# A change to a kernel

A Trainium2 kernel in Tile for eight cores. Each change is traced through the code before it is run; then its result is given, and at the end why.

## The inputs

From the reference program:

~~~python
D_MODEL = 1024
BATCH = 1
SEQ = 1024
DEPTH = 2
D_MIX = D_MODEL
DN_HEADS = 4
DN_HEAD_DIM = 128
DN_WIDTH = DN_HEADS * DN_HEAD_DIM
DN_CONV = 4
CHUNK = 64
SC_WIDTH = D_MIX - DN_WIDTH
SC_GROUPS = 4
SC_GROUP_DIM = SC_WIDTH // SC_GROUPS
SC_CONV = 3
D_FF = ((8 * D_MODEL + 3 * 256 - 1) // (3 * 256)) * 256
W_IN_COLS = 4 * DN_WIDTH + 2 * DN_HEADS + 3 * SC_WIDTH
EPS = 1e-6
kernel_name = 'hybrid_gdn_shortconv_swiglu'
_drawn_inputs = setup_float32
def setup_float32(seed: int = 0) -> dict:
    key = jax.random.key(0)
    ks = jax.random.split(key, 16)
    f32 = jnp.float32
    def nrm(k, shape, scale):
        return jax.random.normal(k, shape, f32) * scale
    def gain(k, shape):
        return 1.0 + 0.02 * jax.random.normal(k, shape, f32)
    x = nrm(ks[0], (BATCH, SEQ, D_MODEL), 1.0)
    norm1_g = gain(ks[1], (DEPTH, D_MODEL))
    w_in = nrm(ks[2], (DEPTH, D_MODEL, W_IN_COLS), D_MODEL ** -0.5)
    dn_conv_w = nrm(ks[3], (DEPTH, DN_CONV, 3 * DN_WIDTH), DN_CONV ** -0.5)
    dn_a_log = jnp.log(jax.random.uniform(ks[4], (DEPTH, DN_HEADS), f32, 1.0, 16.0))
    dt = jnp.exp(jax.random.uniform(ks[5], (DEPTH, DN_HEADS), f32, math.log(1e-3), math.log(1e-1)))
    dn_dt_bias = dt + jnp.log(-jnp.expm1(-dt))
    dn_norm_g = gain(ks[6], (DEPTH, DN_HEAD_DIM))
    sc_conv_w = nrm(ks[7], (DEPTH, SC_CONV, SC_WIDTH), SC_CONV ** -0.5)
    sc_norm_g = gain(ks[8], (DEPTH, SC_WIDTH))
    w_out = nrm(ks[9], (DEPTH, D_MIX, D_MODEL), D_MIX ** -0.5)
    norm2_g = gain(ks[10], (DEPTH, D_MODEL))
    ffn_w_gate = nrm(ks[11], (DEPTH, D_MODEL, D_FF), D_MODEL ** -0.5)
    ffn_w_up = nrm(ks[12], (DEPTH, D_MODEL, D_FF), D_MODEL ** -0.5)
    ffn_w_down = nrm(ks[13], (DEPTH, D_FF, D_MODEL), D_FF ** -0.5)
    final_norm_g = gain(ks[14], (D_MODEL,))
    return {'x': x, 'norm1_g': norm1_g, 'w_in': w_in, 'dn_conv_w': dn_conv_w,
            'dn_a_log': dn_a_log, 'dn_dt_bias': dn_dt_bias, 'dn_norm_g': dn_norm_g,
            'sc_conv_w': sc_conv_w, 'sc_norm_g': sc_norm_g, 'w_out': w_out,
            'norm2_g': norm2_g, 'ffn_w_gate': ffn_w_gate, 'ffn_w_up': ffn_w_up,
            'ffn_w_down': ffn_w_down, 'final_norm_g': final_norm_g}
def setup_float32(seed=0):
    import zlib
    import numpy as np
    out = dict(_drawn_inputs(seed))
    spreads = {}
    factors = {'dn_norm_g': 5.197, 'sc_norm_g': 3.296, 'norm2_g': 3.07, 'final_norm_g': 2.871}
    for name, (base, spread) in spreads.items():
        noise = np.random.default_rng([zlib.crc32(name.encode()), seed]).standard_normal(out[name].shape)
        drawn = base * np.exp(spread * noise) if base else spread * noise
        out[name] = __import__('jax').numpy.asarray(drawn.astype(out[name].dtype))
    for name, factor in factors.items():
        out[name] = (out[name] * factor).astype(out[name].dtype)
    return out
def setup_inputs():
    return {k: jnp.asarray(v).astype(jnp.bfloat16) for k, v in setup_float32(0).items()}
~~~

## The kernel

This version passes the check below. Parts that the changes do not touch are left out, as marked.

~~~python
import contextlib
import math
import concourse.bass as bass
from concourse import mybir
from concourse.libnrt import PhysicalAddress, get_dma_mask_from_physical, logical_to_physical_core_id
G8 = [list(range(8))]
AF = mybir.ActivationFunctionType
ALU = mybir.AluOpType
F32 = mybir.dt.float32
BF = mybir.dt.bfloat16
EPS = 1e-6
ET = mybir.EngineType
def input_shard_spec():
    h4 = ("core_a", "core_b")
    a8 = ("core_a", "core_b", "hbm")
    return {
        "dn_a_log": (None, h4),
        "dn_dt_bias": (None, h4),
        "sc_conv_w": (None, None, h4),
        "sc_norm_g": (None, h4),
        "ffn_w_gate": (None, None, a8),
        "ffn_w_up": (None, None, a8),
        "ffn_w_down": (None, a8, None),
    }
T_K, T_Q, T_V, T_Z, T_GC, T_HV, T_GB = range(7)
FT = [(0, 128), (128, 128), (256, 96)]
def kernel(tc, ins, outs):
# ... lines 28 to 42 left out
    ):
        order.enter_context(tc.manual_schedule(engines={ET.PE, ET.Activation, ET.DVE, ET.Pool, ET.SP}))
        def ps(dtype=F32, cols=512, name="ps"):
            return pp.tile([128, cols], dtype, tag="ps", name=name)
        c_one = cp.tile([128, 1], F32, name="c_one")
        dve.memset(c_one[:], 1.0)
        warm = cp.tile([128, 1], F32, name="warm")
        act.activation(warm[:], c_one[:], AF.Exp)
        x_bf = wp.tile([128, 1024], BF, name="x_bf", tag="xbf")
        parn = [cp.tile([128, 128], BF, name=f"parn{i}") for i in range(2)]
        dve.memset(parn[0][:], 0.0)
        dve.memset(parn[1][:], 0.0)
        par = cp.tile([128, 128], BF, name="par")
# ... lines 56 to 61 left out
        hs = cp.tile([128, 4], BF, name="hs")
        def load_params():
            h_pl = nc.gpsimd.partition_id() // 2
            pool.dma_start(out=par[0:24, :], in_=ins["dn_conv_w"][:, :, :].rearrange("l t (j w) -> (l t j) w", j=3)[:, bass.ds(h_pl * 128, 128)])
            pool.dma_start(out=par[24:30, :], in_=ins["sc_conv_w"][:, :, :].rearrange("l t c -> (l t) c"))
            pool.dma_start(out=par[30:32, :], in_=ins["dn_norm_g"][:, :])
            pool.dma_start(out=par[32:34, :], in_=ins["sc_norm_g"][:, :])
            pool.dma_start(out=hs[:, 0:2], in_=ins["dn_a_log"][:, :].flatten().unsqueeze(0).to_broadcast([128, 2]))
            pool.dma_start(out=hs[:, 2:4], in_=ins["dn_dt_bias"][:, :].flatten().unsqueeze(0).to_broadcast([128, 2]))
            pool.dma_start(out=parn[1][16:32, :], in_=ins["norm2_g"][:, :].rearrange("l (k c) -> (l k) c", c=128))
            pool.dma_start(out=parn[1][32:40, :], in_=ins["final_norm_g"][:].rearrange("(k c) -> k c", c=128))
        offs = {T_K: 512, T_Q: 0, T_V: 1024, T_Z: 1536, T_GB: 2056, T_GC: 2568, T_HV: 3080}
        wab8 = [cp.tile([128, 8, 8], BF, name=f"wab8_{l}") for l in range(2)]
        def load_wab(l):
            nc.sync.dma_start(out=wab8[l][:], in_=ins["w_in"][l, :, 2048:2056].rearrange("(k p) c -> p k c", p=128))
        load_wab(0)
        def hold(t, src):
            if src is not None:
                nc.sync.dma_start(out=t, in_=src)
        def load_win(l, t, lo, hi):
            for i in range(lo, hi):
                nc.sync.dma_start(
                    out=t[:, :, i, :],
                    in_=ins["w_in"][l, :, bass.ds(h_sp * 128 + offs[i], 128)].rearrange("(k p) c -> p k c", p=128),
                )
        def win_tile(l):
            return cp.tile([128, 8, 7, 128], BF, name=f"win_{l}", tag="win")
        win = win_tile(0)
        load_win(0, win, 0, 3)
        def load_wout(l, after):
            t = cp.tile([128, 8, 1024], BF, name=f"wout_{l}", tag="wout")
            hold(t[0:1, 0, 0:1], after)
            nc.sync.dma_start(out=t[:], in_=ins["w_out"][l].rearrange("(k p) c -> p k c", p=128))
            return t
        def load_wgu(l, after):
            r = []
            for nm in ("gate", "up"):
                t = cp.tile([128, 8, 352], BF, name=f"w{nm}_{l}", tag="w" + nm)
                hold(t[0:1, 0, 0:1], after)
                nc.sync.dma_start(out=t[:], in_=ins["ffn_w_" + nm][l].rearrange("(k p) c -> p k c", p=128))
                r.append(t)
            return r
        def load_wd(l, after):
            t = cp.tile([128, 3, 1024], BF, name=f"wd_{l}", tag="wd")
            for m, (o, n) in enumerate(FT):
                hold(t[0:1, m, 0:1], after)
                nc.sync.dma_start(out=t[0:n, m, :], in_=ins["ffn_w_down"][l, o : o + n, :])
            return t
        def tri(name, op, base, cm, step, fill, on, dtype):
            t = cp.tile([128, 128], dtype, name=name)
            pool.memset(t[:], on)
            pool.affine_select(out=t[:], in_=t[:], pattern=[[step, 128]], compare_op=op, fill=fill,
                               base=base, channel_multiplier=cm)
            return t
        ident = tri("ident", ALU.is_equal, 0, 1, -1, 0.0, 1.0, BF)
        load_params()
        wab0 = [cp.tile([128, 8, 128], BF, name=f"wab_{l}") for l in range(2)]
        ones = cp.tile([128, 128], BF, name="ones")
        dve.memset(ones[:], 1.0)
        onesm = cp.tile([128, 128], BF, name="onesm")
        dve.memset(onesm[:], 1.0 / 128)
        onese = cp.tile([128, 128], BF, name="onese")
        dve.memset(onese[:], EPS * 128)
        onef = cp.tile([128, 128], F32, name="onef")
        dve.memset(onef[:], 1.0)
        mhalf = cp.tile([128, 4], F32, name="mhalf")
        dve.memset(mhalf[:], -0.5)
        c_eps = cp.tile([128, 1], F32, name="c_eps")
        dve.memset(c_eps[:], EPS)
        c_oeps = cp.tile([128, 1], F32, name="c_oeps")
        dve.memset(c_oeps[:], EPS * 128 * EPS)
        par8 = cp.tile([128, 4, 2], F32, name="par8")
        dve.memset(par8[:, :, 0:1], 1.0)
        dve.memset(par8[:, :, 1:2], 0.0)
        first_half = cp.tile([128, 1], F32, name="first_half")
        dve.tensor_copy(first_half[:], par8[:].rearrange("p a b -> p (a b)")[:, bass.ds(pid_v, 1)])
        identF = cp.tile([128, 128], F32, name="identF")
        dve.tensor_copy(identF[:], ident[:])
        def per_g(shape, name):
            return [cp.tile(shape, BF, name=f"{name}{g}") for g in range(2)]
# ... lines 142 to 145 left out
        ysend = [cp.tile([128, 8, 8, 64], BF, name="ysend")] * 2
        yrecv = [cp.tile([128, 8, 8, 64], BF, name="yrecv")] * 2
        s_all = []
        for l in range(2):
            s_all.append(cp.tile([128, 9, 128], BF, name=f"s_all{l}"))
        osend = cp.tile([128, 2, 8, 64], BF, name="osend")
        orecv = cp.tile([128, 2, 8, 64], BF, name="orecv")
        for g in range(2):
            pool.memset(own8[g][:, :, :, 0:3], 0.0)
        def norm_sq(g):
            sq = rp.tile([128, 512], BF, name="sq", tag="sq")
            act.activation(sq[:], x[:, g].rearrange("p k t -> p (k t)"), AF.Square)
            return sq
        def norm_gain(g, col):
            xg = rp.tile([128, 8, 64], F32, name="xg", tag="xg")
            pool.tensor_tensor(xg[:], x[:, g], ncol[:, col : col + 8].unsqueeze(2).to_broadcast([128, 8, 64]), ALU.mult)
            return xg
        def norm_rows(sq):
            p = ps(cols=8, name="msc")
            for k in range(8):
                pe.matmul(p[0:64, 0:1], sq[:, 64 * k : 64 * k + 64], ones[:, 0:1], start=(k == 0), stop=(k == 7))
            m = rp.tile([64, 1], F32, name="ms", tag="ms")
            dve.tensor_scalar(m[:], p[0:64, 0:1], 1.0 / 1024, EPS, ALU.mult, ALU.add)
            return m
        def norm_dg(m):
            r = rp.tile([64, 1], F32, name="rstd", tag="rstd")
            pool.tensor_tensor(r[:], m[:], mhalf[0:64, 0:1], ALU.pow)
            dg = rp.tile([64, 64], F32, name="dg", tag="dg")
            dve.tensor_scalar_mul(dg[:], identF[0:64, 0:64], r[:])
            return dg
        def norm_bc(dg):
            rb = ps(cols=64, name="rb")
            pe.matmul(rb[:], onef[0:64, :], dg[:], start=True, stop=True)
            return rb[:]
        def norm_lnexp(sq):
            p = ps(cols=64, name="msb")
            for k in range(8):
                pe.matmul(p[:], ones[:], sq[:, 64 * k : 64 * k + 64], start=(k == 0), stop=(k == 7))
            r = rp.tile([128, 64], F32, name="nrs", tag="nrs")
            act.activation(r[:], p[:], AF.Abs_reciprocal_sqrt, scale=1.0 / 1024, bias=c_eps[:])
            return r[:]
        def bck(rb, lo, hi, n=8):
            return rb[:, lo:hi].unsqueeze(1).to_broadcast([128, n, hi - lo])
        def cpy(p, o, i):
            if p == 0:
                dve.tensor_copy(o, i)
            else:
                act.activation(o, i, AF.Copy)
        def prep_mix(g, xg, rb):
            ov = own8[g][:].rearrange("p (h s) k c -> p s h k c", s=2)
            for s in range(2):
                dve.tensor_tensor(ov[:, s, 0, :, 3:35], xg[:, :, 32 * s : 32 * s + 32], bck(rb, 32 * s, 32 * s + 32), ALU.mult)
            if g == 1:
                dve.tensor_copy(ov[:, 1, 0, :, 0:3], ov[:, 0, 0, :, 32:35])
            for hh in range(1, 4):
                cpy(hh == 2, own8[g][:, 2 * hh : 2 * hh + 2], own8[g][:, 0:2])
        def a2a(cc, sem, dst, src, pat):
            inc = cc.remote_dma_broadcast_einops(dst, src, remote_sem=cc.sems[sem], rearrange=pat)
            cc.wait_inc(cc.sems[sem], inc, acquire=[dst])
        def send_own(cc, sem, g):
            a2a(cc, sem, hT1[g][:], own8[g][:], "R p S k f -> S p R k f")
        def send_mix(g, xg, rb):
            prep_mix(g, xg, rb)
            with tc.collective(replica_groups=G8, shared_outs=[hT1[g][:]], sems=1) as cc:
                send_own(cc, 0, g)
        for l in range(2):
            dve.memset(wab0[l][:], 0.0)
        x = cp.tile([128, 2, 8, 64], F32, name="x")
        sq_t = wp.tile([128, 1024], BF, name="sq_t", tag="lg")
        ss = wp.tile([128, 1], F32, name="ss")
        act.activation(sq_t[:], x_bf[:], AF.Square, accum_out=ss[:])
        pcol = cp.tile([128, 34], F32, name="pcol")
        ncol = cp.tile([128, 40], F32, name="ncol")
        for i in range(2):
# ... lines 220 to 223 left out
            dve.tensor_copy(x[:, 0, 4 * i : 4 * i + 4, :], pv[:, :, 0, :])
            act.activation(x[:, 1, 4 * i : 4 * i + 4, :], pv[:, :, 1, :], AF.Copy)
        parT_ps = ps(BF, 128, "parT_ps")
        pe.transpose(parT_ps[:], parn[0][:], ident[:])
# ... lines 228 to 230 left out
        dg0 = wp.tile([128, 128], F32, name="dg0")
# ... lines 232 to 247 left out
        def make_wab(l):
            t = wab0[l]
            for j in range(2):
                dve.tensor_copy(t[:, :, j : j + 1], wab8[l][:, :, bass.ds(h_v + 4 * j, 1)])
            wab.append(t)
        def make_diag(l):
            t = cp.tile([128, 15, 128], BF, name=f"diag_{l}")
            for j in range(15):
                col = 12 * l + 3 * (j % 4) + (1, 0, 2)[j // 4] if j < 12 else 24 + 3 * l + j - 12
                dve.tensor_scalar(t[:, j, :], ident[:], pcol[:, col : col + 1], 0.5 if j < 12 else 1.0, ALU.mult, ALU.mult)
            diag.append(t)
# ... lines 259 to 263 left out
        hsf = cp.tile([128, 4], F32, name="hsf")
        dve.tensor_copy(hsf[:], hs[:])
        nega = cp.tile([128, 2], F32, name="nega")
        act.activation(nega[:], hsf[:, 0:2], AF.Exp)
        dve.tensor_scalar_mul(nega[:], nega[:], -1.0)
        halfg = cp.tile([128, 2], F32, name="halfg")
# ... lines 270 to 276 left out
        bdm = cp.tile([128, 128], BF, name="bdm")
# ... lines 278 to 282 left out
        obm = cp.tile([128, 128], BF, name="obm")
        dve.tensor_tensor(obm[:], SLb[:], bdm[:], ALU.subtract)
        def cs(c):
            return slice(128 * c, 128 * c + 128)
        def bcm(t, n):
            return t[:].unsqueeze(1).to_broadcast([128, n, 128])
        def c4(ap, n=4):
            return ap.rearrange("p (a b) -> p a b", a=n)
        class Mixer:
            def __init__(self, l, W):
                self.l, self.W = l, W
                self.bufs = {i: wp.tile([128, 515], BF, name=f"pb{i}", tag=f"pb{i}") for i in (T_K, T_Q, T_V, T_GC)}
                self.cv = wp.tile([128, 515], BF, name="cv", tag="cv")
                self.gbt = wp.tile([128, 512], BF, name="gbt", tag="gbt")
                self.zs = wp.tile([128, 512], BF, name="zs", tag="zs")
                self.abrow = [wp.tile([128, 256], F32, name=f"abrow{g}", tag=f"dargT_{g}") for g in range(2)]
                self.so = {i: [wp.tile([128, 256], BF, name=f"so{i}_{p}", tag=f"so{i}_{p}") for p in range(2)] for i in (T_K, T_Q, T_V)}
                self.yb = [wp.tile([128, 256], BF, name=f"yb{p}", tag=f"yb{p}") for p in range(2)]
                self.p = {}
            def mm(self, i, g, k0=0, k1=8):
                if k0 == 0:
                    self.p[i] = ps(name=f"proj{i}")
                p = self.p[i]
                for k in range(k0, k1):
                    lhs = wab[self.l][:, k, :] if i == 9 else self.W[:, k, i, :]
                    pe.matmul(p[:, 0:256].rearrange("p (r t) -> p r t", r=8), lhs, hT1[g][:, :, k, 3:35],
                              start=(k == 0), stop=(k == 7))
            def halos(self, tiles):
                self.h = ps(cols=32, name="halo")
                for n, i in enumerate(tiles):
                    for k in range(8):
                        pe.matmul(self.h[:, 4 * n : 4 * n + 3], self.W[:, k, i, :], hT1[1][:, 7, k, 0:3], start=(k == 0), stop=(k == 7))
                bufs = self.bufs
                for n, i in enumerate(tiles):
                    if i in bufs:
                        dve.tensor_copy(bufs[i][:, 0:3], self.h[:, 4 * n : 4 * n + 3])
                    else:
                        dve.tensor_tensor(self.cv[:, 0:3], self.h[:, 4 * n : 4 * n + 3], bufs[T_GC][:, 0:3], ALU.mult)
            def evac(self, i, g):
                bufs, p = self.bufs, self.p[i]
                sl = slice(256 * g, 256 * g + 256)
                bl = slice(3 + 256 * g, 259 + 256 * g)
                if i in (T_K, T_V):
                    dve.tensor_copy(bufs[i][:, bl], p[:, 0:256])
                elif i in (T_Q, T_GC):
                    act.activation(bufs[i][:, bl], p[:, 0:256], AF.Copy)
                elif i == T_HV:
                    dve.tensor_tensor(self.cv[:, bl], p[:, 0:256], bufs[T_GC][:, bl], ALU.mult)
                elif i == T_GB:
                    act.activation(self.gbt[:, sl], p[:, 0:256], AF.Copy)
                elif i == T_Z:
                    zt = rp.tile([128, 256], F32, name="zt", tag="zt")
                    act.activation(zt[:], p[:, 0:256], AF.Tanh, scale=0.5)
                    dve.scalar_tensor_tensor(self.zs[:, sl], zt[:], 1.0, p[:, 0:256], ALU.add, ALU.mult)
                elif i == 9:
                    cpy(g, self.abrow[g][:], p[:, 0:256])
            def proj(self, i, g):
                self.mm(i, g)
                self.evac(i, g)
            def conv(self, buf, off, taps, d0, p, lo, hi):
                c = ps(cols=256, name="conv")
                for j in range(taps):
                    b = off + j + 256 * p
                    pe.matmul(c[:, lo:hi], diag[self.l][:, d0 + j, :], buf[:, b + lo : b + hi], start=(j == 0), stop=(j == taps - 1))
                return c
            def silu(self, i, p, lo=0, hi=256):
                d0 = {T_K: 0, T_Q: 4, T_V: 8}[i]
                c = self.conv(self.bufs[i], 0, 4, d0, p, lo, hi)
                th = rp.tile([128, 256], F32, name="th", tag="th")
                act.activation(th[:, lo:hi], c[:, lo:hi], AF.Tanh)
                dve.scalar_tensor_tensor(self.so[i][p][:, lo:hi], th[:, lo:hi], 1.0, c[:, lo:hi], ALU.add, ALU.mult)
            def silu3(self, i):
                d0 = {T_K: 0, T_Q: 4, T_V: 8}[i]
                c = self.conv(self.bufs[i], 0, 4, d0, 0, 0, 3)
                m = rp.tile([128, 3], F32, name="m3", tag="m3")
                dve.tensor_scalar_max(m[:], c[:, 0:3], -40.0)
                act.activation(m[:], m[:], AF.Exp, scale=-2.0)
                act.activation(m[:], m[:], AF.Ln, bias=c_one[:])
                act.activation(m[:], m[:], AF.Exp, scale=-1.0)
                dve.scalar_tensor_tensor(self.so[i][0][:, 0:3], c[:, 0:3], 2.0, m[:], ALU.mult, ALU.mult)
            def short(self, p, lo=0, hi=256):
                c = self.conv(self.cv, 1, 3, 12, p, lo, hi)
                dve.tensor_tensor(self.yb[p][:, lo:hi], c[:, lo:hi], self.gbt[:, 256 * p + lo : 256 * p + hi], ALU.mult)
        def keep_warm(n):
            if n == 0:
                return
            p = ps(name="warmp")
            for i in range(n):
                pe.matmul(p[:], ident[:], diag[0][:, 0:4, :].rearrange("p a b -> p (a b)"), start=True, stop=True)
        order.close()
        order.enter_context(tc.manual_schedule(engines={ET.PE, ET.Activation, ET.DVE, ET.SP}))
        class Scal:
            def __init__(self, l, p):
                self.l, self.p = l, p
                def t(nm, n=2):
                    return wp.tile([128, n], F32, name=f"{nm}_{p}", tag=f"{nm}_{p}")
                self.av, self.aab, self.ae, self.g = t("av"), t("aab"), t("ae"), t("g")
                self.bcl, self.beta, self.rk2, self.rk, self.sV, self.sK, self.sA = (
                    t("bcl"), t("beta"), t("rk2"), t("rk"), t("sV"), t("sK"), t("sA"))
                self.cum, self.ecol, self.ssk = t("cum"), t("ecol", 6), t("ssk")
                def m(nm, dt=BF):
                    return wp.tile([128, 256], dt, name=f"{nm}_{p}", tag=f"{nm}_{p}")
                self.Dec, self.DecT, self.ecum = m("Dec"), m("DecT"), m("ecum")
                self.darg, self.dargT, self.cumr = m("darg", F32), m("dargT", F32), m("cumr", F32)
            def cols(self, abrow):
                self.abp = ps(cols=4, name="abp")
                for c in range(2):
                    pe.matmul(self.abp[:, 2 * c : 2 * c + 2], abrow[:, cs(c)], identF[:, 0:2], start=True, stop=True)
            def logs(self):
                a2 = self.abp[:].rearrange("p (a b) -> p a b", b=2)
                l = self.l
                dve.tensor_scalar_add(self.av[:], a2[:, :, 1], hsf[:, 2 + l : 3 + l])
                dve.scalar_tensor_tensor(self.aab[:], self.av[:], -1.0, self.av[:], ALU.mult, ALU.min)
                dve.tensor_scalar_max(self.bcl[:], a2[:, :, 0], -80.0)
                act.activation(self.ae[:], self.aab[:], AF.Exp)
                act.activation(self.ae[:], self.ae[:], AF.Ln, bias=c_one[:])
                act.activation(self.bcl[:], self.bcl[:], AF.Exp, scale=-1.0)
            def logs2(self):
                l = self.l
                dve.scalar_tensor_tensor(self.g[:], self.av[:], 0.0, self.ae[:], ALU.max, ALU.add)
                dve.tensor_scalar_mul(self.g[:], self.g[:], nega[:, l : l + 1])
                dve.tensor_scalar_add(self.bcl[:], self.bcl[:], 1.0)
                dve.reciprocal(self.beta[:], self.bcl[:])
            def cums(self):
                self.cps = ps(cols=8, name="cps")
                g = self.g
                pe.matmul(self.cps[:, 0:2], Uf[:], g[:], start=True, stop=True)
                pe.matmul(self.cps[:, 2:4], onef[:], g[:], start=True, stop=True)
                pe.matmul(self.cps[:, 4:6], SLf[:], g[:], start=True, stop=True)
                self.cump = ps(cols=256, name="cump")
                for c in range(2):
                    pe.matmul(self.cump[:, cs(c)], g[:, c : c + 1].to_broadcast([128, 128]), Uf[:], start=True, stop=True)
                dve.tensor_copy(self.cum[:], self.cps[:, 0:2])
                for c in range(2):
                    dve.tensor_scalar(self.darg[:, cs(c)], self.cump[:, cs(c)], self.cum[:, c : c + 1], 0.0, ALU.subtract, ALU.max)
            def decays(self):
                act.activation(self.ecol[:], self.cps[:, 0:6], AF.Exp)
                act.activation(self.Dec[:], self.darg[:], AF.Exp, scale=-1.0)
                act.activation(self.cumr[:], self.cump[:], AF.Copy)
            def decays2(self):
                for c in range(2):
                    pool.tensor_scalar(self.dargT[:, cs(c)], self.cumr[:, cs(c)], self.cum[:, c : c + 1], 0.0, ALU.subtract, ALU.min)
            def decays3(self):
                act.activation(self.ecum[:], self.cumr[:], AF.Exp)
                act.activation(self.DecT[:], self.dargT[:], AF.Exp)
                pool.affine_select(out=c4(self.DecT[:], 2), in_=c4(self.DecT[:], 2), pattern=[[0, 2], [1, 128]], compare_op=ALU.is_ge,
                                   fill=0.0, base=0, channel_multiplier=-1)
            def knorm(self, cks):
                dve.tensor_scalar_add(self.ssk[:], cks, EPS)
                dve.reciprocal(self.rk2[:], self.ssk[:])
                dve.scalar_tensor_tensor(self.sA[:], self.beta[:], -1.0, self.rk2[:], ALU.mult, ALU.mult)
                pool.tensor_tensor(self.rk[:], self.ssk[:], mhalf[:, 0:2], ALU.pow)
            def knorm2(self):
                dve.tensor_tensor(self.sK[:], self.sA[:], self.ecol[:, 0:2], ALU.mult)
                dve.tensor_tensor(self.sV[:], self.beta[:], self.rk[:], ALU.mult)
        def pr(p):
            return slice(256 * p, 256 * p + 256)
        def g0_steps(l, m):
            sc = Scal(l, 0)
            def s0():
                m.proj(9, 0)
            def s1():
                m.proj(T_K, 0)
            def s2():
                m.mm(T_Q, 0)
            def s3():
                m.mm(T_V, 0)
            def s4():
                m.evac(T_Q, 0)
                m.evac(T_V, 0)
                m.silu(T_K, 0, 3, 256)
                sc.cols(m.abrow[0])
                m.proj(T_Z, 0)
                m.silu(T_Q, 0, 3, 256)
                m.silu(T_V, 0, 3, 256)
                act.preload_act_table_set("natural_log_exp_and_others")
                sc.logs()
                sc.logs2()
                m.proj(T_GC, 0)
                sc.cums()
                m.proj(T_HV, 0)
                sc.decays()
                m.proj(T_GB, 0)
                m.short(0, 2, 256)
                sc.decays2()
                sc.decays3()
            return sc, [s0, s1, s2, s3, s4]
        mx = Mixer(0, win)
        sc0, steps = g0_steps(0, mx)
        for f in steps:
            f()
        for l in range(2):
            proj, mm, evac = mx.proj, mx.mm, mx.evac
            sc1 = Scal(l, 1)
            scs = [sc0, sc1]
            kT, qT, vT = mx.so[T_K], mx.so[T_Q], mx.so[T_V]
            def two(name, shape=(128, 256), tag=None):
                return [wp.tile(list(shape), BF, name=f"{name}{p}", tag=f"{tag or name}{p}") for p in range(2)]
            At, ksq, Adt, Aot, Ad, ktok, Kd = two("At"), two("ksq"), two("Adt"), two("Aot"), two("Ad"), two("ktok"), two("Kd")
            Rr = two("Rr", (128, 2, 256))
            qsq, qdec, qkT = two("qsq"), two("qdec"), two("qkT")
            Gp, Xs, Xps, Ps, Pts = ([None, None] for _ in range(5))
            MMs, Mts, M2s, Rs, R1p = ([None, None] for _ in range(5))
            def tok(col):
                return col.unsqueeze(2).to_broadcast([128, 2, 128])
            def gram(p):
                act.activation(ksq[p][:], kT[p][:], AF.Square)
                Gp[p] = ps(cols=264, name="Gp")
                for c in range(2):
                    pe.matmul(Gp[p][:, cs(c)], kT[p][:, cs(c)], kT[p][:, cs(c)], start=(c == 0), stop=(c == 1))
                for c in range(2):
                    pe.matmul(Gp[p][:, 256 + c : 257 + c], ksq[p][:, cs(c)], ones[:, 0:1], start=(c == 0), stop=(c == 1))
            def adt(p):
                scs[p].knorm(Gp[p][:, 256:258])
                for c in range(2):
                    dve.scalar_tensor_tensor(At[p][:, cs(c)], Gp[p][:, cs(c)], scs[p].sA[:, c : c + 1], scs[p].Dec[:, cs(c)], ALU.mult, ALU.mult)
                dve.tensor_tensor(c4(Adt[p][:], 2), c4(At[p][:], 2), bcm(bdm, 2), ALU.mult)
                pool.tensor_tensor(c4(Aot[p][:], 2), c4(At[p][:], 2), bcm(obm, 2), ALU.mult)
            def solve_start(p):
                Ap = ps(BF, 256, "Ap")
                for c in range(2):
                    pe.transpose(Ap[:, cs(c)], Adt[p][:, cs(c)], ident[:])
                act.activation(Ad[p][:], Ap[:], AF.Copy)
                X = rp.tile([128, 256], BF, name="X", tag=f"X{p}")
                dve.tensor_tensor(c4(X[:], 2), c4(Ap[:], 2), bcm(ident, 2), ALU.add)
                Xs[p] = X
                Ps[p], Pts[p] = Ad[p][:], Adt[p][:]
            def solve_x0(p):
                Xps[p] = ps(cols=256, name="Xp")
                pe.matmul(Xps[p][:], ident[:], Xs[p][:], start=True, stop=True)
            nxtP = [None, None]
            def level(p, lev):
                Ptp = ps(cols=512 if p == 0 else 256, name="Ptp")
                last = lev == 3
                for c in range(2):
                    pe.matmul(Ptp[:, cs(c)], Ps[p][:, cs(c)], Pts[p][:, cs(c)], start=(c == 0), stop=(c == 1 and (last or p == 1)))
                PP = rp.tile([128, 512], BF, name="PP", tag=f"PP{p}")
                if p == 0:
                    if not last:
                        for c in range(2):
                            pe.matmul(Ptp[:, cs(2 + c)], Pts[p][:, cs(c)], Ps[p][:, cs(c)], start=False, stop=(c == 1))
                    w = 256 if last else 512
                    act.activation(PP[:, 0:w], Ptp[:, 0:w], AF.Copy)
                else:
                    act.activation(PP[:, 0:256], Ptp[:], AF.Copy)
                    if not last:
                        Pp = ps(cols=256, name="Pp")
                        for c in range(2):
                            pe.matmul(Pp[:, cs(c)], Pts[p][:, cs(c)], Ps[p][:, cs(c)], start=(c == 0), stop=(c == 1))
                        dve.tensor_copy(PP[:, 256:512], Pp[:])
                nxtP[p] = PP
            def xstep(p):
                PP = nxtP[p]
                Pts[p], Ps[p] = PP[:, 0:256], PP[:, 256:512]
                for c in range(2):
                    pe.matmul(Xps[p][:, cs(c)], Pts[p][:, cs(c)], Xs[p][:, cs(c)], start=False, stop=(c == 1), skip_group_check=True)
                X = rp.tile([128, 256], BF, name="X", tag=f"X{p}")
                cpy(p, X[:], Xps[p][:])
                Xs[p] = X
            def blocks(p):
# ... lines 543 to 547 left out
                M = wp.tile([128, 256], BF, name="M", tag=f"M{p}")
                Mt = wp.tile([128, 256], BF, name="Mt", tag=f"Mt{p}")
                act.activation(Mt[:], Mtp[:], AF.Copy)
                dve.tensor_copy(M[:], Mp[:])
                MMs[p], Mts[p] = M, Mt
# ... lines 553 to 556 left out
            def evR(p):
                Rs[p] = [rp.tile([128, 256], BF, name="R", tag=f"R{p}{c}") for c in range(2)]
                for c in range(2):
                    cpy(c, Rs[p][c][:], R1p[p][c][:])
            def rstep(p, mats):
                for c in range(2):
                    pe.matmul(R1p[p][c][:], mats[p][:, cs(c)], Rs[p][c][:], start=False, stop=True, skip_group_check=True)
                evR(p)
            def square(p):
                M2p = ps(cols=256, name="M2p")
                for c in range(2):
                    pe.matmul(M2p[:, cs(c)], Mts[p][:, cs(c)], MMs[p][:, cs(c)], start=(c == 0), stop=(c == 1))
                M2s[p] = wp.tile([128, 256], BF, name="M2", tag=f"M2{p}")
                cpy(1, M2s[p][:], M2p[:])
            def ktrans(p):
                kp = ps(BF, 256, "kp")
                for c in range(2):
                    pe.transpose(kp[:, cs(c)], kT[p][:, cs(c)], ident[:])
                act.activation(ktok[p][:], kp[:], AF.Copy)
                dve.tensor_tensor(scs[p].sK[:], scs[p].sA[:], scs[p].ecol[:, 0:2], ALU.mult)
                pool.tensor_tensor(Rr[p][:, :, 128:256], c4(ktok[p][:], 2), tok(scs[p].sK[:]), ALU.mult)
                pool.tensor_tensor(c4(Kd[p][:], 2), c4(ktok[p][:], 2), tok(scs[p].ecol[:, 4:6]), ALU.mult)
            def vtrans(p):
                vp = ps(BF, 256, "vp")
                for c in range(2):
                    pe.transpose(vp[:, cs(c)], vT[p][:, cs(c)], ident[:])
                dve.tensor_tensor(scs[p].sV[:], scs[p].beta[:], scs[p].rk[:], ALU.mult)
                dve.tensor_tensor(Rr[p][:, :, 0:128], c4(vp[:], 2), tok(scs[p].sV[:]), ALU.mult)
            def qk(p):
                QKp = ps(cols=256, name="QKp")
                for c in range(2):
                    pe.matmul(QKp[:, cs(c)], kT[p][:, cs(c)], qT[p][:, cs(c)], start=(c == 0), stop=(c == 1))
                dve.tensor_tensor(qkT[p][:], QKp[:], scs[p].DecT[:], ALU.mult)
                pool.tensor_tensor(qdec[p][:], qT[p][:], scs[p].ecum[:], ALU.mult)
                pool.tensor_tensor(qsq[p][:], qT[p][:], qT[p][:], ALU.mult)
            def half(i, lo):
                mm(i, 1, lo, lo + 4)
                if lo:
                    evac(i, 1)
            units = [lambda: half(T_V, 0), lambda: half(T_V, 4), lambda: half(T_Z, 0), lambda: half(T_Z, 4),
                     lambda: mx.silu(T_V, 1), lambda: vtrans(1), lambda: half(T_Q, 0), lambda: half(T_Q, 4),
                     lambda: mx.silu(T_Q, 1), lambda: half(T_GC, 0), lambda: half(T_GC, 4), lambda: half(T_HV, 0), lambda: half(T_HV, 4),
                     lambda: half(T_GB, 0), lambda: half(T_GB, 4)]
            def fill(n=1):
                for _ in range(n):
                    units.pop(0)()
            xch = contextlib.ExitStack()
            cc = xch.enter_context(tc.collective(
                replica_groups=G8, shared_outs=[s_all[l][:, 1:9, :], orecv[:], hTF[0][:], hTF[1][:]], sems=8))
            mx.halos([T_K])
            mm(9, 1, 0, 4)
            mx.silu3(T_K)
            mm(9, 1, 4, 8)
            evac(9, 1)
            mm(T_K, 1, 0, 4)
            gram(0)
            sc1.cols(mx.abrow[1])
            mm(T_K, 1, 4, 8)
            sc1.logs()
            evac(T_K, 1)
            sc1.logs2()
            adt(0)
            mx.halos([T_Q, T_V, T_GC, T_HV])
            sc1.cums()
            mx.silu(T_K, 1)
            solve_start(0)
            act.activation(sc1.ecol[:], sc1.cps[:, 0:6], AF.Exp)
            act.activation(sc1.Dec[:], sc1.darg[:], AF.Exp, scale=-1.0)
            fill()
            solve_x0(0)
            gram(1)
            level(0, 0)
            adt(1)
            fill()
            ktrans(0)
            xstep(0)
            solve_start(1)
            act.activation(sc1.cumr[:], sc1.cump[:], AF.Copy)
            level(0, 1)
            solve_x0(1)
            fill()
            xstep(0)
            sc1.decays2()
            level(1, 0)
            level(0, 2)
            mx.silu(T_V, 0, 0, 3)
            fill()
            xstep(1)
            xstep(0)
            ktrans(1)
            level(1, 1)
            level(0, 3)
            vtrans(0)
            fill()
            xstep(1)
            xstep(0)
            level(1, 2)
            blocks(0)
            sc1.decays3()
            fill()
            xstep(1)
            level(1, 3)
            square(0)
            rstep(0, MMs)
            fill()
            xstep(1)
            mx.silu(T_Q, 0, 0, 3)
            rstep(0, M2s)
            blocks(1)
            fill()
            Mn = wp.tile([128, 512], BF, name="Mn", tag="Mn")
            Qt = two("Qt")
            QP = wp.tile([128, 4, 256], BF, name="QP", tag="actT1")
            def u(c):
                return Rs[c // 2][c % 2][:, 0:128]
            def w_(c):
                return Rs[c // 2][c % 2][:, 128:256]
            def trans(p):
                Mnp = ps(cols=256, name="Mnp")
                for c in range(2):
                    pe.matmul(Mnp[:, cs(c)], w_(2 * p + c), Kd[p][:, cs(c)], start=(c == 0), stop=(c == 1))
                for c in range(2):
                    dve.scalar_tensor_tensor(Mn[:, cs(2 * p + c)], ident[:], scs[p].ecol[:, 2 + c : 3 + c], Mnp[:, cs(c)], ALU.mult, ALU.add)
            def state(n):
# ... lines 681 to 689 left out
                if n < 3:
                    act.activation(QP[:, n + 1, :], st[:], AF.Copy)
                return st
            trans(0)
            square(1)
            rstep(1, MMs)
            fill()
            state(0)
            qk(0)
            rstep(1, M2s)
            fill()
            state(1)
            trans(1)
            fill()
            state(2)
            qk(1)
            fill()
            st = state(3)
            S4 = wp.tile([128, 128], BF, name="S4", tag="S4")
            act.activation(S4[:], st[:], AF.Copy, scale=first_half[:])
            inc = cc.remote_dma_broadcast_einops(s_all[l][:, 1:9, :], S4[:], remote_sem=cc.sems[0], repeat="R p f -> S p R f")
            cc.wait_inc(cc.sems[0], inc, acquire=[s_all[l][:, 1:9, :]])
            act.preload_act_table_set("abs_reciprocal_sqrt_and_small")
            ysq = two("ysq", tag="Ad")
            Qtp = [None, None]
            op = [None, None]
            for p in range(2):
                Qtp[p] = ps(cols=256, name="Qtp")
                for c in range(2):
                    pe.matmul(Qtp[p][:, cs(c)], w_(2 * p + c), qkT[p][:, cs(c)], start=(c == 0), stop=(c == 1))
                dve.tensor_tensor(Qt[p][:], Qtp[p][:], qdec[p][:], ALU.add)
                fill()
            PQ = two("PQ", tag="ktok")
            op = [ps(cols=256, name="op") for p in range(2)]
            PQp = [ps(cols=256, name="PQp") for p in range(2)]
            for c in range(1, 4):
                pe.matmul(PQp[c // 2][:, cs(c % 2)], QP[:, c, 128:256], Qt[c // 2][:, cs(c % 2)], start=(c != 3), stop=(c != 2))
            dve.tensor_copy(PQ[0][:, 128:256], PQp[0][:, 128:256])
            dve.tensor_copy(PQ[1][:], PQp[1][:])
            fill()
            for p in range(2):
                for c in range(2):
                    pe.matmul(op[p][:, cs(c)], u(2 * p + c), qkT[p][:, cs(c)], start=(c == 0), stop=False)
            for c in range(1, 4):
                pe.matmul(op[c // 2][:, cs(c % 2)], QP[:, c, 0:128], Qt[c // 2][:, cs(c % 2)], start=False, stop=False)
            mx.short(0, 0, 2)
            act.activation(ysq[0][:], mx.yb[0][:], AF.Square)
            msy, msp = ps(name="msy"), [ps(cols=256, name="msp") for g in range(2)]
            for p in range(2):
                pe.matmul(msp[p][:], onese[:], qsq[p][:], start=True, stop=False)
            Ssel = wp.tile([128, 1, 128], BF, name="Ssel", tag="Ssel")
            dve.tensor_copy(Ssel[:], s_all[l][:, bass.ds(pid_v, 1), :])
            osq, rs, oz = two("osq", tag="ksq"), two("rs", tag="Adt"), two("oz", tag="Aot")
            pe.matmul(op[0][:, 0:128], Ssel[:, 0, :], Qt[0][:, 0:128], start=False, stop=False)
            pe.matmul(op[0][:, 128:256], Ssel[:, 0, :], PQ[0][:, 128:256], start=False, stop=True)
            pe.matmul(op[1][:], Ssel[:, 0, :], PQ[1][:], start=False, stop=True)
            mx.short(1)
            def grt(ap):
                return ap.rearrange("p (r t) -> p r t", r=8)
            for p in range(2):
                act.activation(osq[p][:], op[p][:], AF.Square)
                pe.matmul(msp[p][:], onesm[:], osq[p][:], start=False, stop=True)
                dve.scalar_tensor_tensor(oz[p][:], op[p][:], halfg[:, l : l + 1], mx.zs[:, pr(p)], ALU.mult, ALU.mult)
            act.activation(ysq[1][:], mx.yb[1][:], AF.Square)
            for p in range(2):
                pe.matmul(msy[:, pr(p)], onesm[:], ysq[p][:], start=(p == 0), stop=(p == 1))
            rsy = wp.tile([128, 512], BF, name="rsy", tag="rsy")
# ... lines 757 to 761 left out
            for g in range(2):
                act.activation(rsy[:, pr(g)], msy[:, pr(g)], AF.Abs_reciprocal_sqrt, bias=c_eps[:])
                gs = slice(32 * g, 32 * g + 32)
                dve.scalar_tensor_tensor(osend[:, 1, :, gs], grt(mx.yb[g][:]), pcol[:, 32 + l : 33 + l], grt(rsy[:, pr(g)]), ALU.mult, ALU.mult)
                a2a(cc, 2 + g, orecv[:, 1, :, gs], osend[:, 1, :, gs], "R p S f -> S p R f")
            wp_ps = [ps(name="wop0"), ps(name="wop1")]
            wo = [t[:].rearrange("p (k g s t) -> p k g s t", k=4, g=2, s=2) for t in wp_ps]
            def wout_mm(gi, gs):
                for hh in range(4):
                    rv = orecv[:, gi].rearrange("p (h s) (g t) -> p h g s t", s=2, g=2)[:, hh, gs]
                    for k in range(8):
                        pe.matmul(wo[k // 4][:, k % 4, gs], wout[:, 4 * gi + hh, cs(k)], rv,
                                  start=(gi == 0 and hh == 0 and k % 4 == 0), stop=(gi == 1 and gs.stop == 2 and hh == 3 and k % 4 == 3), skip_group_check=True)
            keep_warm(7)
            wout_mm(0, slice(0, 2))
            for g in range(2):
                wout_mm(1, slice(g, g + 1))
                keep_warm(2)
                sq = rp.tile([128, 512], BF, name="sq", tag="sq")
# ... lines 781 to 784 left out
                xg = rp.tile([128, 8, 64], F32, name="xg", tag="xg")
# ... lines 786 to 801 left out
            actT = [wp.tile([128, 3, 512], BF, name=f"actT{g}", tag=f"actT{g}") for g in range(2)]
            def gu_mm(g, m, wt, p, k0=0, k1=8):
                o, cnt = FT[m]
                for k in range(k0, k1):
                    pe.matmul(p[0:cnt, :].rearrange("p (r t) -> p r t", r=8), wt[:, k, o : o + cnt],
                              hTF[g][:, :, k, :], start=(k == 0), stop=(k == 7))
            def gu_act(g, m, gp, up):
                o, cnt = FT[m]
                sg = rp.tile([128, 512], BF, name="sg", tag="sg")
                act.activation(sg[0:cnt, :], gp[0:cnt, :], AF.Silu)
                dve.tensor_tensor(actT[g][0:cnt, m, :], up[0:cnt, :], sg[0:cnt, :], ALU.mult)
            def down(g, k0, k1):
                for k in range(k0, k1):
                    p = ps(name="dp")
                    for m, (o, cnt) in enumerate(FT):
                        pe.matmul(p[:], wd[0:cnt, m, cs(k)], actT[g][0:cnt, m, :], start=(m == 0), stop=(m == 2))
                    cpy(k % 2, ysend[g][:, :, k, :], p[:].rearrange("p (r t) -> p r t", r=8))
            def y_send(cc, sem, g, k0, k1):
                a2a(cc, sem, yrecv[g][:, :, k0:k1, :], ysend[g][:, :, k0:k1, :], "R p S k f -> S p R k f")
            def halves(t):
                return t[:].rearrange("p r k t -> p r (k t)").rearrange("p r (s k t) -> p r s k t", s=2, k=8)
            def down_half(s):
                yv = halves(ysend[1])
                for kp in range(4):
                    p = ps(name="dp")
                    for j in range(2):
                        for m, (o, cnt) in enumerate(FT):
                            av = actT[1][0:cnt, m, :].rearrange("p (r s t) -> p r s t", r=8, s=2)[:, :, s, :]
                            pe.matmul(p[:, pr(j)].rearrange("p (r t) -> p r t", r=8), wd[0:cnt, m, cs(2 * kp + j)], av,
                                      start=(j == 0 and m == 0), stop=(j == 1 and m == 2))
                    cpy(kp % 2, yv[:, :, s, 2 * kp : 2 * kp + 2, :], p[:].rearrange("p (j r t) -> p r j t", j=2, r=8))
            def y_send_half(cc, sem, s):
                n = slice(256 * s, 256 * s + 256)
                a2a(cc, sem, yrecv[1][:].rearrange("p r k t -> p r (k t)")[:, :, n], ysend[1][:].rearrange("p r k t -> p r (k t)")[:, :, n], "R p S f -> S p R f")
            def fold(g, k0, k1):
                n = 64 * (k1 - k0)
                p = ps(cols=n, name="yp")
                for r in range(8):
                    pe.matmul(p[:], ident[:], yrecv[g][:, r, k0:k1, :].rearrange("p k t -> p (k t)"), start=(r == 0), stop=(r == 7))
                xs = x[:, g, k0:k1, :].rearrange("p k t -> p (k t)")
                dve.tensor_tensor(xs, xs, p[:], ALU.add)
# ... lines 843 to 858 left out
            if l == 1:
                fo = wp.tile([128, 8, 64], BF, name="fo")
                fin = cp.tile([128, 8, 1024], BF, name="fin", tag="wout")
                fr = wp.tile([128, 1], F32, name="fr")
                rows = [slice(0, 64), slice(64, 96), slice(96, 128)]
                held = wp.tile([1, 1], BF, name="held")
            def to_tokens(rows, xt, sq):
                n = rows.stop - rows.start
                ms, p = ps(cols=8, name="fms"), [ps(BF, 512, "fT") for i in range(2)]
                for k in range(8):
                    pe.matmul(ms[rows, 0:1], sq[:, n * k : n * k + n], ones[:, 0:1], start=(k == 0), stop=(k == 7))
                for k in range(8):
                    pe.transpose(p[k // 4][rows, cs(k % 4)], xt[:, k, :], ident[:])
                return p, ms
            def normalize(rows, p, ms):
                if rows.start == 0:
                    dve.tensor_scalar(fr[rows], ms[rows, 0:1], 1.0 / 1024, EPS, ALU.mult, ALU.add)
                    pool.tensor_tensor(fr[rows], fr[rows], mhalf[rows, 0:1], ALU.pow)
                else:
                    act.activation(fr[rows], ms[rows, 0:1], AF.Abs_reciprocal_sqrt, scale=1.0 / 1024, bias=c_eps[rows])
                dve.tensor_scalar_mul(fin[rows, 0, 0:512], p[0][rows], fr[rows])
                act.activation(fin[rows, 0, 512:1024], p[1][rows], AF.Copy, scale=fr[rows])
            def write(q):
                g, s = q // 2, q % 2
                nc.sync.dma_start(
                    out=out[0, 512 * s + 256 * g : 512 * s + 256 * g + 256, :].rearrange("(r t) d -> t r d", t=32),
                    in_=fin[32 * q : 32 * q + 32],
                )
# ... lines 887 to 899 left out
            def write1():
                nc.sync.dma_start(out=held[:], in_=yrecv[1][0:1, 7, 7, 63:64])
                write(1)
            order.close()
            order.enter_context(tc.manual_schedule(engines={ET.PE, ET.Activation, ET.DVE, ET.Pool, ET.SP}))
            for m in range(3):
# ... lines 906 to 914 left out
                if m == 1:
                    sq = rp.tile([128, 512], BF, name="sq", tag="sq")
# ... lines 917 to 926 left out
            def step(n=1):
                for _ in range(min(n, len(nxt))):
                    nxt.pop(0)()
            ypc = [yrecv[1][:, :, 0:4, :], yrecv[1][:, :, 4:6, :], yrecv[1][:, :, 6:8, :]]
            if l == 0:
                dg = norm_dg(ms0)
                with tc.collective(replica_groups=G8, shared_outs=[hT1[0][:], hT1[1][:], *ypc], sems=5) as cc:
# ... lines 934 to 944 left out
                    wd = load_wd(1, load_after)
                    mx = Mixer(1, win)
                    sc0, nxt = g0_steps(1, mx)
                    step(1)
                    sq = rp.tile([128, 512], BF, name="sq", tag="sq")
                    xg1 = rp.tile([128, 8, 64], F32, name="xg", tag="xg")
# ... lines 951 to 965 left out
            else:
                yv = [yrecv[1][:].rearrange("p r k t -> p r (k t)")[:, :, 256 * i : 256 * i + 256] for i in range(2)]
                with tc.collective(replica_groups=G8, shared_outs=[*yv, *[fin[q, 1:8] for q in rows]], sems=5) as cc:
                    normalize(rows[0], *tk0)
                    down_half(0)
                    finish(cc, 0, rows[0], lambda: None)
                    y_send_half(cc, 1, 0)
                    down_half(1)
                    y_send_half(cc, 2, 1)
                    act.preload_act_table_set("abs_reciprocal_sqrt_and_small")
                    for i in range(2):
                        fx = wp.tile([128, 8, 32], BF, name=f"fx{i}")
                        sq = rp.tile([128, 256], BF, name="sq", tag="sq")
# ... lines 979 to 987 left out
                        normalize(rows[1 + i], *to_tokens(rows[1 + i], fx, sq))
                        finish(cc, 3 + i, rows[1 + i], (write1, lambda: None)[i])
~~~

## The check

Each version is built for the chip and then run in the instruction-level simulator with its race detector on. The run must end, and the outputs must be finite and agree with the reference within bounds. A version can fail by a data race, a semaphore race, a deadlock, NaN or inf, wrong values, a read of memory that it has not written, or a refusal by the build. The simulator fills memory that was never written with NaN and refuses most reads of bytes that still belong to an earlier tile. Tile gives a tile its slot at its first write; tiles of one tag take their slots in the order in which the code first writes them, while other ready work may be reordered; a deadlock over slots is found when the kernel is built.

## Change 1, to the kernel above

~~~diff
--- before.py
+++ after.py
@@ -459,13 +459,7 @@
                 sc.logs()
                 sc.logs2()
                 m.proj(T_GC, 0)
-                sc.cums()
                 m.proj(T_HV, 0)
-                sc.decays()
-                m.proj(T_GB, 0)
-                m.short(0, 2, 256)
-                sc.decays2()
-                sc.decays3()
             return sc, [s0, s1, s2, s3, s4]
         mx = Mixer(0, win)
         sc0, steps = g0_steps(0, mx)
@@ -589,12 +583,13 @@
                 dve.tensor_tensor(qkT[p][:], QKp[:], scs[p].DecT[:], ALU.mult)
                 pool.tensor_tensor(qdec[p][:], qT[p][:], scs[p].ecum[:], ALU.mult)
                 pool.tensor_tensor(qsq[p][:], qT[p][:], qT[p][:], ALU.mult)
-            def half(i, lo):
-                mm(i, 1, lo, lo + 4)
+            def half(i, lo, g=1):
+                mm(i, g, lo, lo + 4)
                 if lo:
-                    evac(i, 1)
-            units = [lambda: half(T_V, 0), lambda: half(T_V, 4), lambda: half(T_Z, 0), lambda: half(T_Z, 4),
-                     lambda: mx.silu(T_V, 1), lambda: vtrans(1), lambda: half(T_Q, 0), lambda: half(T_Q, 4),
+                    evac(i, g)
+            units = [lambda: half(T_GB, 0, 0), lambda: half(T_GB, 4, 0), lambda: half(T_V, 0), lambda: half(T_V, 4),
+                     lambda: half(T_Z, 0), lambda: half(T_Z, 4), lambda: mx.silu(T_V, 1), lambda: vtrans(1),
+                     lambda: half(T_Q, 0), lambda: half(T_Q, 4), lambda: mx.short(0),
                      lambda: mx.silu(T_Q, 1), lambda: half(T_GC, 0), lambda: half(T_GC, 4), lambda: half(T_HV, 0), lambda: half(T_HV, 4),
                      lambda: half(T_GB, 0), lambda: half(T_GB, 4)]
             def fill(n=1):
@@ -604,24 +599,27 @@
             cc = xch.enter_context(tc.collective(
                 replica_groups=G8, shared_outs=[s_all[l][:, 1:9, :], orecv[:], hTF[0][:], hTF[1][:]], sems=8))
             mx.halos([T_K])
-            mm(9, 1, 0, 4)
+            mm(9, 1)
             mx.silu3(T_K)
-            mm(9, 1, 4, 8)
             evac(9, 1)
+            sc0.cums()
+            sc0.decays()
             mm(T_K, 1, 0, 4)
             gram(0)
             sc1.cols(mx.abrow[1])
             mm(T_K, 1, 4, 8)
             sc1.logs()
+            adt(0)
             evac(T_K, 1)
             sc1.logs2()
-            adt(0)
-            mx.halos([T_Q, T_V, T_GC, T_HV])
+            sc0.decays2()
+            fill()
+            mx.silu(T_K, 1)
             sc1.cums()
-            mx.silu(T_K, 1)
             solve_start(0)
             act.activation(sc1.ecol[:], sc1.cps[:, 0:6], AF.Exp)
             act.activation(sc1.Dec[:], sc1.darg[:], AF.Exp, scale=-1.0)
+            act.activation(sc1.cumr[:], sc1.cump[:], AF.Copy)
             fill()
             solve_x0(0)
             gram(1)
@@ -631,11 +629,12 @@
             ktrans(0)
             xstep(0)
             solve_start(1)
-            act.activation(sc1.cumr[:], sc1.cump[:], AF.Copy)
             level(0, 1)
+            mx.halos([T_Q, T_V, T_GC, T_HV])
             solve_x0(1)
             fill()
             xstep(0)
+            sc0.decays3()
             sc1.decays2()
             level(1, 0)
             level(0, 2)
@@ -732,7 +731,6 @@
                     pe.matmul(op[p][:, cs(c)], u(2 * p + c), qkT[p][:, cs(c)], start=(c == 0), stop=False)
             for c in range(1, 4):
                 pe.matmul(op[c // 2][:, cs(c % 2)], QP[:, c, 0:128], Qt[c // 2][:, cs(c % 2)], start=False, stop=False)
-            mx.short(0, 0, 2)
             act.activation(ysq[0][:], mx.yb[0][:], AF.Square)
             msy, msp = ps(name="msy"), [ps(cols=256, name="msp") for g in range(2)]
             for p in range(2):
~~~

### Trace

1. The diff, hunk by hunk.
- `g0_steps`: s4 loses `sc.cums()`, `sc.decays()`, `m.proj(T_GB, 0)`, `m.short(0, 2, 256)`, `sc.decays2()`, `sc.decays3()`. These touch cps, cump, Dec, DecT, ecum, `gbt[:, 0:256]` and `yb[0]`.
- `half` gains `g`. `units` gains `half(T_GB, 0, 0)` and `half(T_GB, 4, 0)` at the front and `mx.short(0)` in the middle.
- Main sequence: `mm(9, 1)` is undivided, `sc0.cums/decays/decays2` are inserted, `adt(0)` moves up, the second `halos` moves down, `mx.silu(T_K, 1)` precedes `sc1.cums()`, one `fill()` is added and the sc1 `cumr` copy moves up.
- Later: `halos([T_Q, T_V, T_GC, T_HV])` follows `level(0, 1)`, and `sc0.decays3()` precedes `sc1.decays2()`.
- Tail: `mx.short(0, 0, 2)` is removed.

2. Does the relocated sc0 chain still produce before it is read? `cums` reads `self.g`, written by `logs2`, which stays in s4. `decays` writes `ecol` and `Dec`. The first readers are in `adt(0)` (`scs[p].Dec`), now after `sc0.decays()`, and `ktrans(0)` (`ecol[:, 0:2]`, `ecol[:, 4:6]`), later still. `DecT` and `ecum` are read first in `qk(0)`, after `state(0)`; `sc0.decays3()` stands far ahead of it. This closes.

3. Does the tag shared by `abrow` and `dargT` suffer? `abrow[0]` and sc0's `dargT` both use `dargT_0`. `abrow[0]` is first written by `evac(9, 0)` in s0 and last read by `sc.cols(m.abrow[0])` in s4. `dargT` is first written by `decays2`, now later. The order of first writes is unchanged, and the reader of the older tile is already issued. The same holds for `abrow[1]`: `sc1.cols(mx.abrow[1])` precedes `sc1.decays2()`.

4. Key path of group 1. `evac(T_K, 1)` writes `bufs[T_K][:, 259:515]`; `silu(T_K, 1)` reads columns 256 to 514. Columns 256 to 258 come from `evac(T_K, 0)`. The moved `halos` does not feed this read, since `mx.halos([T_K])` is separate. `gram(1)` follows `silu(T_K, 1)`. Closed.

5. Moved halos. Readers of halo columns are `silu(T_V, 0, 0, 3)`, `silu(T_Q, 0, 0, 3)` and `short(0)`. All come after `level(0, 1)`. The HV halo multiplies `bufs[T_GC][:, 0:3]`, written one position earlier in the same loop on DVE. Tile generates the dependency waits. Closed.

6. Units against fills. The old list has 15 entries. The old printed fills are: after sc1 `Dec` (1), after `adt(1)` (2), after `solve_x0(1)` (3), after `silu(T_V, 0, 0, 3)` (4), after `vtrans(0)` (5), after `sc1.decays3()` (6), after `rstep(0, MMs)` (7), after `blocks(1)` (8), after `rstep(1, MMs)` (9), after `rstep(1, M2s)` (10), after `trans(1)` (11), after `qk(1)` (12), two in the `Qtp` loop (13, 14), and after the copy of `PQp[1]` (15). 15 entries meet 15 pops. A further executed pop in the left-out bodies would have met an empty list in `units.pop(0)()`.

7. The new list: GB g0 twice, V twice, Z twice, `silu(T_V, 1)`, `vtrans(1)`, Q twice, `short(0)`, `silu(T_Q, 1)`, GC twice, HV twice, GB g1 twice. That is 18 entries. The diff adds a single `fill()`, after `sc0.decays2()`, and every call keeps `n=1`, so 16 pops. Hunk offsets (-6, +1, +3, +1, -1) match the printed lines, so no other added fill exists.

8. Run by hand. Pop 1 opens GB g0; pop 2 finishes it and writes `gbt[:, 0:256]`. Pops 3 and 4 are V; 5 and 6 are Z; 7 is `silu(T_V, 1)`; 8 is `vtrans(1)`, before `blocks(1)`. Pops 9 and 10 are Q; 11 is `short(0)`; 12 is `silu(T_Q, 1)` after `trans(1)`, before `qk(1)`. Pop 13 and 14 are GC; 15 and 16 are HV, the last one after the `PQp[1]` copy. `half(T_GB, 0)` and `half(T_GB, 4)` remain in the list.

9. Is anyone else writing `gbt[:, 256:512]`? `evac` writes `self.gbt[:, sl]` with `sl = slice(256 * g, 256 * g + 256)`. With g=1 the only printed caller for T_GB is `half(T_GB, 4)`, which is not popped. `mx.short(1)` stands after the `op[1]` matmuls and evaluates `self.gbt[:, 256 * p + lo : 256 * p + hi]` with p=1, lo=0, hi=256, that is `gbt[:, 256:512]`. Lines 757 to 761 are left out, but they come after that read and cannot supply it.

10. What do those bytes hold in layer 0? `gbt` has its own tag, its only written half is columns 0 to 255, and no earlier tile of that tag exists. The DVE multiply therefore reads 128 by 256 bf16 values never written, filled with NaN. If that read were let through, `yb[1]` carries NaN into `ysq[1]`, then `msy`, then `osend`, and so to all cores.

11. Remaining places, briefly. `short(0)` at pop 11 reads `cv` columns 1 to 258: the halo part and HV g0 are both written earlier, and `gbt[:, 0:256]` was written at pop 2. It covers columns 0 to 255 of `yb[0]`, so the removed `short(0, 0, 2)` is made good. `ysq[0]` reads `yb[0]` afterwards.

12. PSUM slots: a pair of halves leaves one projection bank open across a fill, as before. Pop 15 to 16 holds HV beside two `op` and two `PQp` tiles, where GB stood before; five of them plus transient tiles. The `ps` slot count is left out, so nothing further is claimed. Pool instructions in `decays2` and `decays3` read SBUF `cumr`, `cum` and `DecT`, not PSUM, in keeping with the rule on the Trainium skill's "PSUM — Partial Sum Buffer" page.

13. Weighing. The certain fault is the count: 18 units, 16 pops, so the group 1 gate projection is never issued, while `mx.short(1)` reads its destination. It does not depend on schedule and occurs in layer 0. The direct event is a read of never-written SBUF; NaN in later values is its consequence and the second candidate. The forecast is a failure by an unwritten read.

Verdict before the run: it reads memory that it has not written, or goes out of bounds (chance of passing: 3 in 100).

### Result

The version read memory that it had not written, or went out of bounds.

~~~text
concourse.bass_interp.WorkerFailure: Worker process crashed during simulation: 1 (exit code 1), 2 (exit code 1), 4 (exit code 1), 5 (exit code 1), 6 (exit code 1), 7 (exit code 1), 8 (exit code 1)
Worker 1 raised RuntimeError: Attempt to read data for sbuf tensor gbt_326 (id: 69) accessed memory that's uninitialized
(The other workers' errors are in this exception's `raised`, and on stderr.)
~~~

## Trying a fix

Steps 7 to 10 found this fault: worker 1's unwritten sbuf tensor gbt_326 (id: 69) is `gbt`, whose group 1 half `mx.short(1)` reads while both group 1 `T_GB` units remain queued. Two more pops are needed; `fill(3)` after the `PQ[1]` copy supplies them before that read.

~~~diff
--- before.py
+++ after.py
@@ -726,5 +726,5 @@
             dve.tensor_copy(PQ[0][:, 128:256], PQp[0][:, 128:256])
             dve.tensor_copy(PQ[1][:], PQp[1][:])
-            fill()
+            fill(3)
             for p in range(2):
                 for c in range(2):
~~~

The pops become 18 for 18 units in both layers, and `gbt[:, 256:512]` is written before `mx.short(1)`. All earlier units keep their places. At the patched line HV closes before GB opens, and the `op` tiles have no first write yet, so PSUM demand stays low. What remains is a second fault hidden by the first, in the moved `cums`, `decays` or `halos` calls, or in left-out lines; their printed dependencies all hold, so passing is likely. Chance of passing: 88 in 100.

The patched version passed the check.

The run confirms that 18 pops for 18 units let the whole check pass; the patched version was not run on a chip. The patch cures the fault, since the missing projection is now issued. It gives up spreading the last `T_HV` unit and both group 1 `T_GB` units over separate fills: they run back to back before the `op` matmuls. Likely, two more pops at earlier fills would also serve, if the `ps` slot count, which is left out, allows them.

## Why change 1 failed

The rule comes from the code and the message: each entry of `units` runs only if a `fill()` pops it, so a lengthened list needs as many more pops, ahead of every reader of what its last entries write. In the passing kernel 15 pops met 15 entries, which protected `mx.short(1)`.

A chip would be harmed too: the group 1 gate is never computed, so `yb[1]` would hold products with leftover SBUF bytes (not run).

The trace in hindsight. The forecast was right, by the real cause. Steps 6 to 9 decided it: 15 old pops, 18 entries and 16 new pops recount correctly, and steps 9 and 10 carry the missing writes to the reader.

Step 12 is false in "five of them": between pops 15 and 16 the two `op` tiles have only been named; their first writes come after pop 16, and a slot is given at the first write. HV and two `PQp` tiles make three.

The message settles that the unwritten read of `gbt` is what the check meets. The patched version's pass shows that no second fault lay behind it under the check. The `ps` slot count was left out, and step 12 claimed nothing on it.

To carry over. When a change adds entries to a work list that is drained by scattered single pops, count entries against pops and trace the entries left over to whatever reads their output.
